# A change to a kernel

A Trainium2 kernel in raw Bass. Each change is traced through the code before it is run; then its result is given, and at the end why.

## The inputs

From the reference program:

~~~python
D_MODEL = 1024
BATCH = 1
SEQ = 256
DEPTH = 2
GRID_W = 64
CTX_LEN = 256
ROPE_THETA = 10000.0
NORM_EPS = 1e-6
SUBLN_EPS = 1e-5
LN_EPS = 1e-5
Q_BLOCK = 128
A_GROUPS = 8
A_WIDTH = D_MODEL // 2
A_GROUP_DIM = A_WIDTH // A_GROUPS
A_CHUNK = 128
B_HEADS = 4
B_HEAD_DIM = 64
B_V_DIM = 2 * B_HEAD_DIM
B_WIDTH = B_HEADS * B_V_DIM
B_QK = B_HEADS * 2 * B_HEAD_DIM
EVEN_IN = 3 * A_WIDTH + 2 * B_QK + 2 * B_WIDTH
EVEN_MIX = A_WIDTH + B_WIDTH
EVEN_SPLITS = (A_WIDTH, 2 * A_WIDTH, 3 * A_WIDTH, 3 * A_WIDTH + B_QK,
               3 * A_WIDTH + 2 * B_QK, 3 * A_WIDTH + 2 * B_QK + B_WIDTH)
C_HEADS = 8
C_NOPE = 128
C_ROPE = 64
C_V = 128
C_Q_RANK = 256
C_KV_RANK = 128
C_WIDTH = C_HEADS * C_V
ODD_IN = C_Q_RANK + C_KV_RANK + C_ROPE + C_WIDTH
ODD_SPLITS = (C_Q_RANK, C_Q_RANK + C_KV_RANK, C_Q_RANK + C_KV_RANK + C_ROPE)
N_EVEN = (DEPTH + 1) // 2
N_ODD = DEPTH // 2
F32 = jnp.float32
GLA_HEADS = 4
GLA_VW = D_MODEL // 2
GLA_DV = GLA_VW // GLA_HEADS
GLA_LORA = 16
def setup_inputs(seed=0):
    out = dict(first_inputs(seed))
    for name, value in second_inputs(seed + 1).items():
        if name != "x":
            out[name + "_2"] = value
    return out
def setup_inputs(seed=0):
    import zlib
    import numpy as np
    out = dict(_drawn_inputs(seed))
    spreads = {}
    factors = {'norm_w': 4.775,
     'ada_b': 3.534,
     'a_bs': 7.172,
     'a_ln_w': 7.886,
     'a_ln_b': 8.0,
     'b_lq1': 4.838,
     'b_lk1': 2.781,
     'b_lq2': 200.0,
     'b_lk2': 4.395,
     'b_subln_w': 6.906,
     'c_q_norm_w': 8.0,
     'c_kv_norm_w': 8.0,
     'gla_a_b_2': 4.827,
     'gla_norm_g_2': 4.761,
     'rwkv_w2_2': 8.0,
     'rwkv_a0_2': 3.099,
     'rwkv_k_k_2': 3.323,
     'rwkv_lnx_g_2': 2.803,
     'rwkv_lnx_b_2': 4.949}
    for name, (base, spread) in spreads.items():
        noise = np.random.default_rng([zlib.crc32(name.encode()), seed]).standard_normal(out[name].shape)
        drawn = base * np.exp(spread * noise) if base else spread * noise
        out[name] = __import__('jax').numpy.asarray(drawn.astype(out[name].dtype))
    for name, factor in factors.items():
        out[name] = (out[name] * factor).astype(out[name].dtype)
    return out
~~~

## The kernel

This version passes the check below. Parts that the changes do not touch are left out, as marked.

~~~python
import math
from contextlib import ExitStack, contextmanager
import numpy as np
import concourse.bass as bass
from concourse import mybir
F32 = mybir.dt.float32
F32R = mybir.dt.float32r
BF16 = mybir.dt.bfloat16
U32 = mybir.dt.uint32
ALU = mybir.AluOpType
ACT = mybir.ActivationFunctionType
AX_X = mybir.AxisListType.X
P = 128
D = 1024
KC = D // P
T = 256
# ... lines 17 to 33 left out
P_H, P_K, P_N = 8, 16, 128
# ... lines 35 to 49 left out
def constants():
    i = np.arange(P)
    tiles = lambda a: np.concatenate([a[:P], a[P:]], -1)
    parts = {
# ... lines 54 to 56 left out
        "iota": np.tile(i, (P, 1)) * 1.0,
# ... lines 58 to 71 left out
    at, off = {}, 0
    for name, a in parts.items():
        at[name] = (off, a.shape[1])
        off += a.shape[1]
    return np.concatenate(list(parts.values()), 1).astype(np.float32), at
def masks():
# ... lines 78 to 87 left out
    at, off = {}, 0
    for name, x in parts.items():
        at[name] = (off, x.shape[1])
        off += x.shape[1]
    return np.concatenate(list(parts.values()), 1).astype(np.uint32), at
# ... lines 93 to 112 left out
    def step(self, ins):
        ins.then_inc(self.sem, 1)
        self.n += 1
        return self.n
    def settle(self, eng, n=None):
        eng.wait_ge(self.sem, self.n if n is None else n)
def spread(ap, axis, n):
    a = ap.unsqueeze(axis)
    shape = list(a.shape)
    shape[axis] = n
    return a.broadcast_to(shape)
# ... lines 124 to 131 left out
        self.bank = [ctx.enter_context(nc.psum_tensor(f"bank{b}", [P, BANK], F32)) for b in range(BANKS)]
# ... lines 133 to 151 left out
    def sb(self, name, shape, dt=F32):
        self.made[name] = self.made.get(name, 0) + 1
        if self.made[name] > 1:
            name = f"{name}_{self.made[name]}"
        return self.ctx.enter_context(self.nc.sbuf_tensor(name, shape, dt))
# ... lines 157 to 289 left out
        before = dict(k.ndrained)
# ... lines 291 to 377 left out
def modulation(k):
# ... lines 379 to 381 left out
    with k.room():
# ... lines 383 to 386 left out
        with nc.Block() as block:
# ... lines 388 to 418 left out
            def _(dve):
# ... lines 420 to 429 left out
                for layer in range(2):
# ... lines 431 to 433 left out
                    S.step(dve.tensor_tensor(mod, bank[:, :, 0, :], spread(k.col("ada_b", 24 * layer, 24), 2, 2), ALU.add))
# ... lines 435 to 438 left out
                    S.step(dve.scalar_tensor_tensor(out=scale, in0=scale, scalar=1.0, in1=spread(k.col("norm_w", 8 * layer, 8), 2, 2),
# ... lines 440 to 561 left out
def rope_axial(eng, k, x, cos, sin, heads, tmp, S=None):
    S = S or k.pool
# ... lines 564 to 568 left out
    for s in range(2):
        for e in range(2):
            S.step(eng.tensor_tensor(t4[:, :, s, e, :], x4[:, :, s, 1 - e, :], spread(s4[:, s, e, :], 1, heads), ALU.mult))
    S.settle(eng)
    x3, t3 = x.rearrange("p (h d) -> p h d", h=heads), tmp.rearrange("p (h d) -> p h d", h=heads)
    S.step(eng.tensor_tensor(x3, x3, spread(cos, 1, heads), ALU.mult))
# ... lines 575 to 583 left out
def spatial_gating(k, proj, wsT, row, const, mix, lam):
# ... lines 585 to 597 left out
    with nc.Block() as block:
# ... lines 599 to 617 left out
        def _(dve):
# ... lines 619 to 629 left out
            def gate(m):
# ... lines 631 to 633 left out
                dve.tensor_tensor(o3, k.bank[m % 2][:, :].rearrange("p (g d) -> p g d", g=A_G),
                                  spread(k.col("a_bs", 0, 8), 2, 64), ALU.add).then_inc(gated, 1)
# ... lines 636 to 668 left out
def diff_attention(k, proj, qT, kT, row, nlam, mix):
# ... lines 670 to 682 left out
    with nc.Block() as block:
# ... lines 684 to 752 left out
        def _(dve):
# ... lines 754 to 790 left out
            for m in range(TC // P):
                out = mix[:, m, A_W:D].rearrange("p (h v) -> p h v", h=B_H)
                S.step(dve.tensor_tensor(out, out, spread(ss[:, B_H * m:B_H * m + B_H], 2, B_V), ALU.mult))
# ... lines 794 to 1161 left out
        k, S = self.k, self.k.dve
# ... lines 1163 to 1206 left out
    project(k, (k.xh, k.xl), T, widths, outs, store, owner, loads=loads)
def recurrent_prepare(k, b, const):
# ... lines 1209 to 1220 left out
    def shift_in(eng, S, x, d, c0, c1):
# ... lines 1222 to 1224 left out
        S.step(eng.tensor_tensor(d[:, c0:c1, :], d[:, c0:c1, :], spread(k.col("mu_rkv", c0, c1 - c0), 2, T), ALU.mult))
        S.settle(eng)
        return eng.tensor_tensor(x[:, c0:c1, :], x[:, c0:c1, :], d[:, c0:c1, :], ALU.add)
    with nc.Block() as block:
# ... lines 1229 to 1293 left out
        def _(dve):
# ... lines 1295 to 1304 left out
            S.step(dve.tensor_tensor(A(gz), k.bank[0][:, :].rearrange("p (f t) -> p f t", f=2),
                                     spread(k.col("gla_a_b", 0, 2), 2, T), ALU.add))
# ... lines 1307 to 1309 left out
            S.step(dve.tensor_tensor(A(b["kk"]), raw[:, 4:8, :], spread(k.col("k_k", 0, 4), 2, T), ALU.mult))
# ... lines 1311 to 1324 left out
            for f in range(2):
                x = b["gla"][:, f, :].rearrange("p (c t) -> p c t", t=CH)
                ins = dve.tensor_tensor(b["gout"][:, f, :].rearrange("p (c t) -> p c t", t=CH),
                                        spread(x[:, :, CH - 1], 2, CH), x, ALU.subtract)
# ... lines 1329 to 1355 left out
            S.step(dve.tensor_tensor(A(t1), A(t1), spread(k.col("k_a", 0, 4), 2, T), ALU.mult))
# ... lines 1357 to 1361 left out
            S.step(dve.tensor_tensor(A(b["rk"]), A(b["rk"]), spread(k.col("r_k", 0, 4), 2, T), ALU.mult))
            dve.wait_ge(exps, 6)
            S.step(dve.scalar_tensor_tensor(out=A(b["at"]), in0=A(b["kk"]), scalar=-1.0, in1=A(b["la"]), op0=ALU.mult, op1=ALU.mult))
# ... lines 1365 to 1375 left out
def chunk_matrices(k, b, mask):
# ... lines 1377 to 1379 left out
    kinds = [("XT", "bt", "at", "joinT1", 8), ("LT", "bt", "at", "before", 8), ("X", "at", "bt", "join1", 8),
             ("MakT", "kt", "at", "before", 8), ("MrbT", "bt", "rt", "upto", 8), ("MrkT", "kt", "rt", "upto", 8),
             ("AT", "gki", "gqi", "upto", 4)]
    jobs = [(kind, m, g) for kind in kinds for m in range(2) for g in range(2)]
    with nc.Block() as block:
# ... lines 1385 to 1392 left out
        def _(act):
            for name in ("XT", "X"):
                act.activation(b[name][:, :, :], spread(k.ident[:, :], 1, 16), ACT.Copy).then_inc(copied, 1)
            act.wait_ge(filled, 1)
            zeros = b["Z"].rearrange("p a b -> p (a b)")[:, 0:P]
            act.activation(b["MrbT"][:, :, :], spread(zeros, 1, 16), ACT.Copy).then_inc(copied, 1)
        @block.tensor
        def _(pe):
            for n, ((_, left, right, _, heads), m, g) in enumerate(jobs):
                fills.wait_free(pe, n)
                r = slice(64 * g, 64 * g + 64)
                for j in range(heads // 2):
                    mm = pe.matmul(fills.bank(n)[:, j * P:j * P + P], b[left][r, j, m * P:m * P + P],
# ... lines 1406 to 1408 left out
        def _(dve):
            for n, ((dst, _, _, which, heads), m, g) in enumerate(jobs):
# ... lines 1411 to 1415 left out
                fills.drain(n, dve.copy_predicated(b[dst][:, u:u + nu, :], spread(mask(which), 1, nu),
# ... lines 1417 to 1420 left out
def invert(k, b, mask):
# ... lines 1422 to 1427 left out
    with nc.Block() as block:
# ... lines 1429 to 1462 left out
        def _(dve):
            for i, m in enumerate(levels):
                for g in range(4):
                    n = 12 * i + 4 + 2 * g
                    fills.wait_full(dve, n + 1)
                    for j, (name, which) in enumerate((("X", f"join{m}"), ("XT", f"joinT{m}"))):
                        fills.drain(n + j, dve.copy_predicated(b[name][:, 4 * g:4 * g + 4, :], spread(mask(which), 1, 4),
# ... lines 1470 to 1473 left out
def recurrences(k, b):
    nc = k.nc
    R, U = k.small_f32[:, 0:512], k.small_f32[:, 512:1024]
# ... lines 1477 to 1484 left out
    with nc.Block() as block:
        k.begin()
        @block.tensor
        def _(pe):
# ... lines 1489 to 1498 left out
            for c in range(T // CH):
# ... lines 1500 to 1503 left out
                for h in range(8):
                    mm = pe.matmul(half(0, 1, h)[r, :], b["at"][rows(h), h // 2, t], b["Z"][rows(h), h // 2, :],
# ... lines 1506 to 1546 left out
        def _(dve):
# ... lines 1548 to 1556 left out
            for c in range(T // CH):
# ... lines 1558 to 1564 left out
                S.step(dve.tensor_tensor(b["S"][:, :, :], b["S"][:, :, :], spread(b["gdec"][:, :, last], 2, P), ALU.mult))
                S.settle(dve)
                dve.wait_ge(s3, 2 * c + 1)
                dve.tensor_tensor(b["S"][:, :, :], b["S"][:, :, :], k.bank[5][:, 0:2 * P].rearrange("p (f e) -> p f e", f=2),
                                  ALU.add).then_inc(s3_out, 1)
# ... lines 1570 to 1573 left out
                dve.tensor_tensor(b["Z"][:, :, :], b["Z"][:, :, :], spread(b["dec"][:, :, last], 2, 64), ALU.mult).then_inc(s3_out, 1)
# ... lines 1575 to 1591 left out
def recurrent_finish(k, b, row, mix):
# ... lines 1593 to 1598 left out
    with nc.Block() as block:
# ... lines 1600 to 1605 left out
        def _(dve):
# ... lines 1607 to 1616 left out
            do(dve.tensor_tensor(flat(y, 64), flat(y, 64), spread(mean[:, :], 2, 64), ALU.subtract))
# ... lines 1618 to 1620 left out
            do(dve.tensor_tensor(flat(y, 64), flat(y, 64), spread(var[:, :], 2, 64), ALU.mult))
            do(dve.tensor_tensor(y[:, :, :], y[:, :, :], spread(row("lnx_g"), 1, 2), ALU.mult))
            do(dve.tensor_tensor(y[:, :, :], y[:, :, :], spread(row("lnx_b"), 1, 2), ALU.add))
            do(dve.tensor_tensor(flat(t, 64), flat(b["v"], 64), spread(b["bonus"][:, :], 2, 64), ALU.mult))
# ... lines 1625 to 1627 left out
        def _(pool):
            S = k.pool
            S.step(pool.tensor_tensor(b["gg"].rearrange("p m (h e) -> p (m h) e", e=G_V), b["gg"].rearrange("p m (h e) -> p (m h) e", e=G_V),
                                      spread(row("gla_g"), 1, 8), ALU.mult))
            pool.wait_ge(gla_rms, 1)
            S.step(pool.tensor_tensor(flat(go, G_V), flat(go, G_V), spread(k.small_f32[:, 40:48], 2, G_V), ALU.mult))
# ... lines 1634 to 1646 left out
def recurrent_layer(k):
# ... lines 1648 to 1655 left out
    with k.room():
# ... lines 1657 to 1667 left out
        with k.room():
            for n, f in (("gdec", 2), ("dec", 4), ("gqi", 2), ("at", 4), ("rt", 4), ("rk", 4)):
# ... lines 1670 to 1740 left out
def rotate_halves(eng, S, x, heads, cos, sin, tmp):
# ... lines 1742 to 1746 left out
    S.step(eng.tensor_tensor(t3, x3, spread(sin, 1, 2 * heads), ALU.mult))
    S.settle(eng)
    S.step(eng.tensor_tensor(x3, x3, spread(cos, 1, 2 * heads), ALU.mult))
# ... lines 1750 to 1830 left out
def sparse_layer(k):
    d = k.d
    with k.room():
        b = {}
        mixT = k.sb("mixT3_hi", [P, S_H, T], F32R), k.sb("mixT3_lo", [P, S_H, T], F32R)
        with k.room():
            n0 = CONST_AT["cosA"][0]
            n1 = CONST_AT["notcausal"][0] + CONST_AT["notcausal"][1]
            cs = k.sb("consts3", [P, n1 - n0])
            def const(name, m=None):
                o, n = CONST_AT[name]
                if m is None:
                    return cs[:, o - n0:o - n0 + n].rearrange("p (m t) -> p m t", m=2)
                return cs[:, o - n0 + m * (n // 2):o - n0 + (m + 1) * (n // 2)]
            for name, shape in (("q", [P, 2, D]), ("kv", [P, 2, 2 * S_D]), ("qi", [P, 2, 512]), ("kw", [P, 2, I_D + I_H]),
                                ("ki2", [P, 2, 2 * I_D]), ("wi", [P, 2, I_H]), ("qT", [P, S_H, T]), ("kT", [P, T]),
                                ("qiT", [P, 4, T]), ("ki2T", [P, T]), ("score", [P, 2, T]), ("bias", [P, 2, T])):
                b[name] = k.sb("s_" + name, shape)
            with k.room():
                norm = LayerNorm(k, ("ffn_g", 0), ("ffn_b", 0), "ffn0", k.sb("ln_work", [P, KC + 2, T]))
                sparse_project(k, b, norm, [(cs[:, :], d["const"][:, n0:n1])])
            with k.room():
                sparse_rotate(k, b, const)
            jobs = []
            for m in range(2):
                t = slice(m * P, m * P + P)
                jobs += [([b["q"][:, m, 512 * g + P * f:512 * g + P * f + P] for f in range(4)], b["qT"][:, 4 * g:4 * g + 4, t]) for g in range(2)]
                jobs += [([b["qi"][:, m, P * f:P * f + P] for f in range(4)], b["qiT"][:, :, t]), ([b["kv"][:, m, 0:S_D]], b["kT"][:, t]),
                         ([b["ki2"][:, m, :]], b["ki2T"][:, t])]
            to_feature_major(k, jobs, "sparse")
            with k.room():
                select_keys(k, b, const)
            def scores_of(pe, unit, out):
                m, h = unit
                return pe.matmul(out, b["qT"][:, h, m * P:m * P + P], b["kT"][:, :], start=True, stop=True)
            def store(dve, u, bank):
                m, h = u
                t = slice(m * P, m * P + P)
                k.dve.step(dve.tensor_copy(mixT[0][:, h, t], bank))
                k.dve.settle(dve)
                return dve.tensor_tensor(mixT[1][:, h, t], bank, mixT[0][:, h, t].bitcast(F32), ALU.subtract)
            with k.room():
                attention(k, [(m, h) for m in range(2) for h in range(S_H)], T, scores_of,
                          lambda u, c: b["kv"][:, c, S_D:2 * S_D], S_D ** -0.5, lambda u: b["bias"][:, u[0], :], store, "sparse")
        project_out(k, mixT, T, to_residual(k), "sparse")
PAIR = 2
STREAM = P_N // PAIR
ROUND = SLOTS
ROUNDS = STREAM // ROUND // 2
STEPS = ROUND * PAIR
POOL_ROUNDS = 5
HALF_J = P_N // 2
GROUP = 4
SMALL = 17 * T
QUART = PART // P
def peer_source(k, layer, side, j):
    if side == "u":
        return k.d["peer_uT"][layer, bass.ds(j, PAIR)].rearrange("j p k i -> p j (k i)")
    return k.d["peer_v_2"][layer].rearrange("(i j) d -> i j d", j=P_N)[:, bass.ds(j, PAIR), :]
def peer_queries(k, qT, norm, loads):
    project(k, (k.xh, k.xl), T, [WB] * 4, lambda b: [("feature", [(0, P), (P, 2 * P)])],
            lambda name, eng, b, i, bank: copy(name, eng, qT[:, 2 * b:2 * b + 2, :], bank[:, :].rearrange("p (h t) -> p h t", h=2)),
            lambda b, i: "dve", norm=norm, loads=loads)
class Peer:
    def __init__(self, k, layer, hidden, qT, keys, iota, iota16):
        self.k, self.layer, self.hidden, self.qT, self.keys, self.iota16 = k, layer, hidden, qT, keys, iota16
        self.o = HALF_J * T
        self.s = self.scratch(2 * 16 * P_N).rearrange("p (m i n) -> p m i n", m=2, i=16)
        self.v16 = self.scratch(512).rearrange("p (m i n) -> p m i n", m=2, i=16)
        self.i16 = self.scratch(512).bitcast(U32).rearrange("p (m i n) -> p m i n", m=2, i=16)
        self.i16f = self.scratch(512).rearrange("p (m i n) -> p m i n", m=2, i=16)
        self.cand = self.scratch(2 * P_H * 256).rearrange("p (m i n) -> p m i n", m=2, i=P_H)
        self.best = self.scratch(256).rearrange("p (m i n) -> p m i n", m=2, i=P_H)
        self.pos = self.scratch(256).bitcast(U32).rearrange("p (m i n) -> p m i n", m=2, i=P_H)
        self.half = self.scratch(512).bitcast(U32).rearrange("p (m s n) -> p m s n", m=2, s=2)
        self.halff = self.scratch(512).rearrange("p (m s n) -> p m s n", m=2, s=2)
        self.pick = self.scratch(P * 16).rearrange("p (i n) -> p i n", n=16)
        self.sums = self.scratch(16).rearrange("p (m n) -> p m n", m=2)
        self.row_of, self.col_of = (self.scratch(256).rearrange("p (m n) -> p m n", m=2) for _ in range(2))
        self.gate = self.scratch(256).rearrange("p (m i n) -> p m i n", m=2, i=P_H)
        self.rest = self.scratch(256)
        self.iota = iota
        self.iota2 = k.sb("iota2", [P, P, 2], BF16)
        self.iota1 = k.sb("iota1", [P, P], BF16)
        at = 0
        def small(*shape):
            nonlocal at
            n = int(np.prod(shape))
            at += n
            return k.small[:, at - n:at]
        fold = lambda view, names, **sizes: view.rearrange("p (" + names + ") -> p " + names, **sizes)
# ... lines 1922 to 1929 stand in the diff
        self.scored, self.copied, self.shifted, self.exped, self.picked, self.turned, self.ready, self.dense, self.applied, \
            self.stored, self.hh_ready, self.hl_ready, self.hot_ready = (k.sem(f"peer_{n}{layer}") for n in (
                "scored", "scores_copied", "shifted", "exped", "picked", "picks_turned", "onehots_ready", "gates_dense",
                "gates_applied", "up_stored", "hidden_hi_ready", "hidden_lo_ready", "column_onehots"))
    def scratch(self, n):
        self.o += n
        assert self.o <= P_N * T - P
        return self.hidden[:, self.o - n:self.o]
    def begin(self):
        k = self.k
        k.begin()
        self.b0, self.h0 = k.taken, k.nparts
        assert k.fed == self.b0 + SLOTS, "the ring is full of the first slots"
        k.taken += 2 * STREAM
        k.nparts += 2 * STREAM * PARTS
        k.free_at += [(k.lo_ready, self.h0 + PARTS * (b + 1)) for b in range(2 * STREAM)]
    def high(self, act, r, s, q):
        k = self.k
        slot = (self.b0 + s) % SLOTS
        if q == 0:
            act.wait_ge(k.landed[slot], r * 16 + 16 * ((self.b0 + s) // SLOTS + 1))
        act.wait_ge(k.consumed, r * (ROUND * PARTS) + (self.h0 + s * PARTS + q - PARTS + 1))
        act.activation(k.hi[q][:, :], k.ring[slot][:, q * PART:q * PART + PART], ACT.Copy).then_inc(k.hi_ready, 1)
    def low(self, eng, r, s, q):
        k = self.k
        slot = (self.b0 + s) % SLOTS
        eng.wait_ge(k.hi_ready, r * (ROUND * PARTS) + (self.h0 + s * PARTS + q + 1))
        eng.tensor_tensor(k.lo[q][:, :], k.ring[slot][:, q * PART:q * PART + PART], k.hi[q][:, :].bitcast(F32),
                          ALU.subtract).then_inc(k.lo_ready, 1)
    def wait_parts(self, pe, r, s, q):
        k = self.k
        pe.wait_ge(k.hi_ready, r * (ROUND * PARTS) + (self.h0 + s * PARTS + q + 1))
        pe.wait_ge(k.lo_ready, r * (ROUND * PARTS) + (self.h0 + s * PARTS + q + 1))
    def scores(self, pe):
        for n in range(8):
            m, g, side = n // 4, (n // 2) % 2, n % 2
            r = slice(64 * side, 64 * side + 64)
            for j in range(4):
                h = 4 * g + j
                mm = pe.matmul(self.k.bank[n][:, j * P:j * P + P], self.qT[r, h, m * P:m * P + P], self.keys[r, h, :], start=True, stop=True)
            mm.then_inc(self.scored, 1)
    def up_column(self, pe, r, s, j):
        k = self.k
        if j == 0:
            pe.wait_ge(self.stored, r * ROUND + (s + 1))
        for q in (2 * j, 2 * j + 1):
            self.wait_parts(pe, r, s, q)
            for c in range(QUART):
                cc = (q % 2) * QUART + c
                w = slice(c * P, c * P + P)
                for n, (a, b) in enumerate(((k.hi, k.xh), (k.hi, k.xl), (k.lo, k.xh))):
                    mm = pe.matmul(k.bank[s][:, j * T:j * T + T], a[q][:, w], b[:, cc, :], start=(cc == 0 and n == 0),
                                   stop=(cc == KC - 1 and n == 2))
            mm.then_inc(k.consumed, 1)
    def down_column(self, pe, r, s, j, first=False, last=False):
        k = self.k
        count = r * STEPS + (s * PAIR + j + 1 - P_N)
        pe.wait_ge(self.hh_ready, count)
        pe.wait_ge(self.hl_ready, count)
        for q in (2 * j, 2 * j + 1):
            self.wait_parts(pe, r, s, q)
            for c in range(QUART):
                cc = (q % 2) * QUART + c
                w = slice(c * P, c * P + P)
                out = k.bank[cc // 2][:, (cc % 2) * T:(cc % 2) * T + T]
                for n, (a, b) in enumerate(((k.hi, self.hh), (k.hi, self.hl), (k.lo, self.hh))):
                    mm = pe.matmul(out, a[q][:, w], b[:, j, :], start=first and cc % 2 == 0 and n == 0,
                                   stop=last and cc % 2 == 1 and n == 2, skip_group_check=True)
            mm.then_inc(k.consumed, 1)
    def dense_gates(self, pe, r, n):
        k = self.k
        g = n % 2
        pe.wait_ge(self.ready, r * STEPS + (n + 1 - HALF_J))
        for t in range(GROUP):
            for part in range(3):
                mm = pe.matmul(k.bank[4 + g][:, t * HALF_J:(t + 1) * HALF_J], self.left[:, g, t, :], self.right[:, g, part, :, t],
                               start=(t == 0 and part == 0), stop=(t == GROUP - 1 and part == 2), skip_group_check=True)
        mm.then_inc(self.dense, 1)
    def turn_picks(self, pe):
        k = self.k
# ... lines 2010 to 2066 left out
            self.high(act, 0, 0, q)
        for n in range(8):
            m, g, side = n // 4, (n // 2) % 2, n % 2
            act.wait_ge(self.scored, n + 1)
            dst = self.s[:, m, :, :].rearrange("p (h c) n -> p h c n", c=2)[:, 4 * g:4 * g + 4, side, :]
            act.activation(dst, k.bank[n][:, :].rearrange("p (h n) -> p h n", h=4), ACT.Copy).then_inc(self.copied if n < 4 else self.stored, 1)
        with act.Fori(0, ROUNDS - 2) as r:
            for s in range(ROUND):
                self.up_slot(act, r, s)
        act.wait_ge(self.shifted, 2)
        act.activation(self.gate, self.gate, ACT.Exp).then_inc(self.exped, 1)
        with act.Fori(0, ROUNDS + 2) as r:
            for s in range(ROUND):
                self.up_slot(act, r + (ROUNDS - 2), s)
        act.wait_ge(self.applied, HALF_J)
        self.hidden_high(act, 2 * ROUNDS, 0)
        with act.Fori(0, ROUNDS - 1) as r:
            for s in range(ROUND):
                self.down_slot(act, r + 2 * ROUNDS, s)
        for s in range(ROUND):
            self.down_slot(act, 3 * ROUNDS - 1, s, gated=s == ROUND - 1)
        with act.Fori(0, ROUNDS - 1) as r:
            for s in range(ROUND):
                self.down_slot(act, r + 3 * ROUNDS, s)
        for s in range(ROUND):
            self.down_slot(act, 4 * ROUNDS - 1, s, last=s == ROUND - 1)
    def select(self, dve):
        k, S = self.k, self.k.dve
        s, v16, i16, i16f, cand, best, pos, half, halff, pick, gate = (
            self.s, self.v16, self.i16, self.i16f, self.cand, self.best, self.pos, self.half, self.halff, self.pick, self.gate)
        def top16(rows, values, indices):
            for i, x in enumerate(rows):
                S.step(dve.max(values(i)[:, 0:8], x))
            S.settle(dve)
            for i, x in enumerate(rows):
                S.step(dve.max_index(indices(i)[:, 0:8], values(i)[:, 0:8], x))
            S.settle(dve)
            for i, x in enumerate(rows):
                S.step(dve.match_replace(x, values(i)[:, 0:8], x, GONE))
            S.settle(dve)
            for i, x in enumerate(rows):
                S.step(dve.max(values(i)[:, 8:16], x))
            S.settle(dve)
            for i, x in enumerate(rows):
                S.step(dve.max_index(indices(i)[:, 8:16], values(i)[:, 8:16], x))
        for m in range(2):
            dve.wait_ge(self.stored if m else self.copied, 4)
            top16([s[:, m, i, :] for i in range(16)], lambda i: v16[:, m, i, :], lambda i: i16[:, m, i, :])
            S.settle(dve)
            S.step(dve.tensor_copy(i16f[:, m, :, :], i16[:, m, :, :]))
            vv = v16[:, m, :, :].rearrange("p (h c) n -> p h c n", c=2)
            S.step(dve.tensor_tensor(cand[:, m, :, :].rearrange("p h (a b) -> p h a b", a=16),
                                     spread(vv[:, :, 0, :], 3, 16), spread(vv[:, :, 1, :], 2, 16), ALU.add))
            S.settle(dve)
            top16([cand[:, m, h, :] for h in range(P_H)], lambda i: best[:, m, i, :], lambda i: pos[:, m, i, :])
            S.settle(dve)
            dve.tensor_tensor(gate[:, m, :, :], best[:, m, :, :], spread(best[:, m, :, 0], 2, 16), ALU.subtract).then_inc(self.shifted, 1)
            p = pos[:, m, :, :].rearrange("p h n -> p (h n)")
            S.step(dve.tensor_single_scalar(half[:, m, 0, :], p, 4, ALU.logical_shift_right))
            S.step(dve.tensor_single_scalar(half[:, m, 1, :], p, 15, ALU.bitwise_and))
            S.settle(dve)
            S.step(dve.tensor_copy(halff[:, m, :, :], half[:, m, :, :]))
            S.settle(dve)
            ii = i16f[:, m, :, :].rearrange("p (h c) n -> p h c n", c=2)
            for side, out in ((0, self.row_of), (1, self.col_of)):
                S.step(dve.tensor_tensor(pick, spread(halff[:, m, side, :], 2, 16), spread(self.iota16, 1, P_H * 16), ALU.is_equal))
                S.settle(dve)
                p4 = pick.rearrange("p (h n) a -> p h n a", h=P_H)
                S.step(dve.tensor_tensor(p4, p4, spread(ii[:, :, side, :], 2, 16), ALU.mult))
                S.settle(dve)
                S.step(dve.tensor_reduce(out[:, m, :], pick, AX_X, ALU.add))
                S.settle(dve)
    def normalise(self, dve):
        S, gate = self.k.dve, self.gate
        dve.wait_ge(self.exped, 1)
        S.step(dve.tensor_reduce(self.sums, gate, AX_X, ALU.add))
        S.settle(dve)
        S.step(dve.reciprocal(self.sums, self.sums))
        S.settle(dve)
        dve.tensor_tensor(gate, gate, spread(self.sums, 3, 16), ALU.mult).then_inc(self.picked, 1)
# ... lines 2147 to 2153 stand in the diff
        S.step(dve.tensor_tensor(self.rest, k.bank[7][:, 0:T], self.gateT[:, 0, :], ALU.subtract))
        S.settle(dve)
        S.step(dve.tensor_copy(self.gateT[:, 1, :], self.rest))
        S.settle(dve)
        S.step(dve.tensor_tensor(self.gateT[:, 2, :], self.rest, self.gateT[:, 1, :], ALU.subtract))
        S.settle(dve)
    def onehots(self, dve, phase, r, n):
        g = n % 2
        at = bass.ds(r * (STEPS * GROUP) + n * GROUP, GROUP)
        if phase or n:
            dve.wait_ge(self.ready, r * STEPS + (phase * HALF_J + n))
        j = self.iota2[:, phase * HALF_J:(phase + 1) * HALF_J, :]
# ... lines 2166 to 2174 stand in the diff
    def apply(self, dve, phase, r, n):
        dve.wait_ge(self.dense, r * STEPS + (phase * HALF_J + n + 1))
        h = self.hidden.rearrange("p (j t) -> p j t", t=T)[:, phase * HALF_J:(phase + 1) * HALF_J, bass.ds(r * (STEPS * GROUP) + n * GROUP, GROUP)]
        gates = self.k.bank[4 + n % 2][:, 0:GROUP * HALF_J].rearrange("p (t j) -> p j t", t=GROUP)
        dve.tensor_tensor(h, h, gates, ALU.mult).then_inc(self.applied, 1)
    def hidden_low(self, dve, r, n):
        dve.wait_ge(self.hh_ready, r * STEPS + (n + 1))
        dve.tensor_tensor(self.hl[:, n % 2, :], self.hidden[:, bass.ds(r * (STEPS * T) + n * T, T)], self.hh[:, n % 2, :].bitcast(F32),
                          ALU.subtract).then_inc(self.hl_ready, 1)
    def low_block(self, dve, r, n):
        for q in range(2 * (n % PAIR), 2 * (n % PAIR) + 2):
            self.low(dve, r + n // STEPS, n % STEPS // PAIR, q)
    def gate_step(self, dve, phase, r, n, last=False):
        if not last:
            self.onehots(dve, phase, r, n + 1)
        self.low_block(dve, r + (phase + 1) * ROUNDS, n + 1)
        if phase == 0:
            dve.wait_ge(self.stored, ROUND + STREAM // 2)
        self.apply(dve, phase, r, n)
    def vector(self, dve):
        k = self.k
        k.dve.step(dve.tensor_copy(self.iota1[:, :], self.iota))
        k.dve.step(dve.tensor_copy(self.iota2[:, :, :], spread(self.iota, 2, 2)))
        self.select(dve)
        dve.wait_ge(k.lo_ready, self.h0 + POOL_ROUNDS * ROUND * PARTS)
        with dve.Fori(POOL_ROUNDS, ROUNDS - 2) as r:
            for n in range(STEPS):
                self.low_block(dve, r, n)
        for n in range(STEPS):
            self.low_block(dve, ROUNDS - 2, n)
            if n == 1:
                self.normalise(dve)
        for n in range(STEPS):
            self.low_block(dve, ROUNDS - 1, n)
            if n == PAIR + 1:
                self.split_gates(dve)
                self.onehots(dve, 0, 0, 0)
        self.low_block(dve, ROUNDS, 0)
        with dve.Fori(0, ROUNDS - 1) as r:
            for n in range(STEPS):
                self.gate_step(dve, 0, r, n)
        for n in range(STEPS):
            self.gate_step(dve, 0, ROUNDS - 1, n, n == STEPS - 1)
        self.onehots(dve, 1, 0, 0)
        self.hidden_low(dve, 0, 0)
        with dve.Fori(0, ROUNDS - 1) as r:
            for n in range(STEPS):
                self.gate_step(dve, 1, r, n)
                self.hidden_low(dve, r, n + 1)
        for n in range(STEPS):
            self.gate_step(dve, 1, ROUNDS - 1, n, n == STEPS - 1)
            self.hidden_low(dve, ROUNDS - 1, n + 1)
        with dve.Fori(0, ROUNDS - 1) as r:
            for n in range(STEPS):
                self.low_block(dve, r + 3 * ROUNDS, n + 1)
                self.hidden_low(dve, r + ROUNDS, n + 1)
        for n in range(STEPS - 1):
            self.low_block(dve, 4 * ROUNDS - 1, n + 1)
            self.hidden_low(dve, 2 * ROUNDS - 1, n + 1)
        y = k.y
        for q in range(KC // 2):
            at = slice(2 * q, 2 * q + 2)
            k.dve.step(dve.tensor_tensor(y[:, at, :], k.xh[:, at, :].bitcast(F32), k.xl[:, at, :].bitcast(F32), ALU.add))
        k.dve.settle(dve)
        dve.wait_ge(k.consumed, self.h0 + 4 * ROUNDS * ROUND * PARTS)
        for q in range(KC // 2):
            at = slice(2 * q, 2 * q + 2)
            k.dve.step(dve.scalar_tensor_tensor(out=y[:, at, :], in0=y[:, at, :], scalar=DN_ALPHA,
                                                in1=k.bank[q][:, :].rearrange("p (c t) -> p c t", c=2), op0=ALU.mult, op1=ALU.add))
    def gpsimd(self, pool):
        with pool.Fori(0, POOL_ROUNDS) as r:
            for s in range(ROUND):
                for q in range(PARTS):
                    self.low(pool, r, s, q)
    def load_slot(self, sync, side, r, s, j):
        k = self.k
        slot = (self.b0 + s) % SLOTS
        sync.wait_ge(k.lo_ready, r * (ROUND * PARTS) + (self.h0 + PARTS * (s + 1) - ROUND * PARTS))
        sync.dma_start(k.ring[slot][:, :].rearrange("p (j n) -> p j n", j=PAIR), peer_source(k, self.layer, side, j)).then_inc(k.landed[slot], 16)
    def sync(self, sync):
        with sync.Fori(0, 2 * ROUNDS - 1) as r:
            for s in range(ROUND):
                self.load_slot(sync, "u", r + 1, s, r * STEPS + (STEPS + PAIR * s))
        with sync.Fori(0, 2 * ROUNDS) as r:
            for s in range(ROUND):
                self.load_slot(sync, "v", r + 2 * ROUNDS, s, r * STEPS + PAIR * s)
        self.k.fed += 2 * STREAM - SLOTS
        self.k.feed(sync, 2 * STREAM)
def peer_layer(k, layer):
    nc, d = k.nc, k.d
    c = lambda name: d["const"][:, CONST_AT[name][0]:CONST_AT[name][0] + CONST_AT[name][1]]
    with k.room():
        iota16 = k.sb("iota16", [P, 16])
        hidden = k.sb("hidden", [P, P_N * T])
        iota = hidden[:, P_N * T - P:P_N * T]
        view = lambda o, n, t=T: hidden[:, o * t:(o + n) * t].rearrange("p (a b) -> p a b", a=n)
        qT, keys = view(0, P_H), view(2 * P_H, P_H, P_N)
        norm = LayerNorm(k, ("mix_g", 8 * layer), ("mix_b", 8 * layer), f"mix{layer}", view(HALF_J, KC + 2))
        peer_queries(k, qT, norm, [(iota, c("iota")), (iota16[:, :], c("iota16")), (keys, d["sub_keysT"][:, layer])])
        peer = Peer(k, layer, hidden, qT, keys, iota, iota16[:, :])
        with nc.Block() as block:
            peer.begin()
            @block.tensor
            def _(pe):
                peer.tensor(pe)
# ... lines 2280 to 2309 left out
def second_block(k, out):
    nc = k.nc
    k.small = k.sb("small", [P, SMALL], BF16)
    k.small_f32 = k.small.bitcast(F32)
# ... lines 2314 to 2402 left out
~~~

## The check

Each version is built for the chip and then run in the instruction-level simulator with its race detector on. The run must end, and the outputs must be finite and agree with the reference within bounds. A version can fail by a data race, a semaphore race, a deadlock, NaN or inf, wrong values, a read of memory that it has not written, or a refusal by the build. The simulator fills memory that was never written with NaN and refuses most reads of bytes that still belong to an earlier tile. The race detector takes semaphore waits and drains, with what follows from them, as order. Queue order serves between TensorE's matmuls and transposes, except in the row-tile case below; on another engine it does not order a compute instruction's write after an earlier compute instruction's read, whatever the distance. It also counts as data races, when nothing orders them, two engines on one PSUM bank and 32-partition quadrant, reads included; two matmuls from different row tiles of one tiling mode into one bank and quadrant; and two Pool instructions in which different Q7 cores both read or both write the same 16 partitions, the cores being counted from each operand's start partition. A wait on an engine's compute instruction covers its earlier compute instructions. Most reads of SBUF or PSUM bytes last written under another tensor's name are refused, padding included.

## Change 1, to the kernel above

~~~diff
--- before.py
+++ after.py
@@ -1922,8 +1922,7 @@
         self.left = fold(small(2, GROUP, P), "g t i", g=2, t=GROUP)
         self.right = fold(small(2, 3, HALF_J, GROUP), "g q j t", g=2, t=GROUP, q=3)
         self.hot = fold(small(HALF_J, GROUP), "j t", t=GROUP)
-        self.rowT = fold(small(T, 2), "t c", c=2)
-        self.colT = small(T)
+        self.rowT, self.colT = small(T), small(T)
         self.gateT = fold(small(3, T), "q t", q=3)
         self.hh = k.sb("hidden_hi", [P, 2, T], F32R)
         self.hl = k.sb("hidden_lo", [P, 2, T], F32R)
@@ -2147,7 +2146,7 @@
     def split_gates(self, dve):
         k, S = self.k, self.k.dve
         dve.wait_ge(self.turned, 1)
-        S.step(dve.tensor_copy(self.rowT[:, :, :], spread(k.bank[6][:, 0:T], 2, 2)))
+        S.step(dve.tensor_copy(self.rowT[:, :], k.bank[6][:, 0:T]))
         S.step(dve.tensor_copy(self.colT[:, :], k.bank[6][:, T:2 * T]))
         S.step(dve.tensor_copy(self.gateT[:, 0, :], k.bank[7][:, 0:T]))
         S.settle(dve)
@@ -2166,9 +2165,7 @@
         hot = self.hot.rearrange("p j (a c) -> p j a c", c=2)
         col = self.colT[:, at].rearrange("p (a c) -> p a c", c=2)
         dve.tensor_tensor(hot, spread(j, 2, GROUP // 2), spread(col, 1, HALF_J), ALU.is_equal).then_inc(self.hot_ready, 1)
-        left = self.left[:, g, :, :].rearrange("p t (a c) -> p t a c", c=2)
-        i = self.iota1.rearrange("p (a c) -> p a c", c=2)
-        dve.tensor_tensor(left, spread(i, 1, GROUP), spread(self.rowT[:, at, :], 2, P // 2), ALU.is_equal)
+        dve.tensor_tensor(self.left[:, g, :, :], spread(self.iota1[:, :], 1, GROUP), spread(self.rowT[:, at], 2, P), ALU.is_equal)
         dve.wait_ge(self.hot_ready, r * STEPS + (phase * HALF_J + n + 1))
         dve.tensor_tensor(self.right[:, g, :, :, :], spread(self.hot[:, :, :], 1, 3), spread(self.gateT[:, :, at], 2, HALF_J),
                           ALU.mult).then_inc(self.ready, 1)
~~~

### Trace

1. Hunks, in order.
   - Hunk 1: `rowT` shrinks from `small(T, 2)` folded to [P, 256, 2] to a flat `small(T)`, [P, 256] bf16. `colT` follows it, so `colT` and `gateT` move inside `k.small`.
   - Hunk 2: the copy from PSUM bank 6 columns 0:256 into `rowT` loses its doubling broadcast.
   - Hunk 3: the one-hot compare into `self.left[:, g, :, :]` goes from pair-split 4-D views to 3-D views of `left`, `iota1` and `rowT`. No semaphore line changes.

2. Hunk 1, layout. `small` adds `n` to `at` and returns `k.small[:, at - n:at]`.
   - `left` takes 2·4·128 = 1024 elements, 0..1024.
   - `right` takes 2·3·64·4 = 1536, to 2560.
   - `hot` takes 64·4 = 256, to 2816.
   - Before: `rowT` 512 to 3328, `colT` 256 to 3584, `gateT` 768 to 4352 = 17·256, exactly `SMALL`.
   - After: `rowT` 2816..3072, `colT` 3072..3328, `gateT` 3328..4096. These views leave the last 256 elements unused.
   
   All offsets are even element counts, so each bf16 start is a multiple of 2 bytes, the element alignment the Trainium skill's SBUF page requires. The assignment `self.rowT, self.colT = small(T), small(T)` evaluates left to right, giving two disjoint slices. Space closes.

3. Do the moved bytes get written, under this name, before the first read? All three views are slices of the one `k.small`. `split_gates` writes every element of `rowT` (256 from `bank[6][:, 0:T]`), of `colT` (256 from `T:2 * T`) and of `gateT` 0, 1 and 2, with `S.settle(dve)` after the first group and after each later one. The only printed reads are in `onehots`, first called as `self.onehots(dve, 0, 0, 0)` directly after `self.split_gates(dve)`. No view of `Peer` reaches 4096..4352 any more in printed lines. Lines 2010 to 2066 are left out, but the printed `turn_picks` header and the wait on `turned` place its result in banks 6 and 7.

4. Hunk 2. `dve.tensor_copy(self.rowT[:, :], k.bank[6][:, 0:T])` has shapes [128, 256] on both sides, with one PSUM input into SBUF, which VectorE may do. `dve.wait_ge(self.turned, 1)` still precedes it. The count of `S.step` calls stays the same, so later `settle` values hold. Are the values exact in bf16? Row picks are indices 0..127, whole numbers within eight significant bits, and the old copy stored them in bf16 too.

5. Hunk 3, shapes. `self.left[:, g, :, :]` is [128, 4, 128].
   - `spread(self.iota1[:, :], 1, GROUP)`: [128, 128] becomes [128, 1, 128], broadcast to [128, 4, 128].
   - `spread(self.rowT[:, at], 2, P)`: [128, 4] becomes [128, 4, 1], broadcast to [128, 4, 128].
   
   All agree. Element (t, i) is `iota1[i] == rowT[t]`, which is what the old version computed: there i = 2a + c and both copies of `rowT` held the same value. The dynamic `at` slices a flat 256-element view just as `self.colT[:, at]` does in the line above.
   
   Index range: first trip r=0, n=0 gives 0..4. With STEPS = SLOTS·2, r·(STEPS·4) + 4n runs over HALF_J = 64 groups, and the last is 252..256. Inside 256.

6. Operand legality. Both inputs and the output are SBUF, bf16, starting at partition 0, so no quadrant mismatch arises. A stride-0 innermost input rules out the 2×_1P mode, whose condition is step ±1 on every tensor; the Trainium skill's VectorE page gives 1× as working for any stride. That costs time only. `iota1` is written in `vector` by `k.dve.step(...)` before `select`, whose `S.settle(dve)` calls wait for it.

7. Ordering on `left`. Does the slower write race PE?
   - Read after write: the compare has no increment, but the later `right` write carries `.then_inc(self.ready, 1)`, and `dense_gates` waits `ready` n+1. A wait on an engine's compute instruction covers its earlier compute instructions.
   - Write after read: for n = 2 the write to g = 0 follows `apply(0)`, because `gate_step(0)` ends in `apply(0)`, which waits `dense` ≥ 1, the matmuls that read g = 0. `gate_step(1)` then issues `onehots(2)`.
   - Phase change: `onehots(1, 0, 0)` follows `apply(0, …, 63)`, `dense` ≥ 64.
   - On the engine itself, `dve.wait_ge(self.ready, …n)` orders against the prior `left` write.
   
   Closed by counts untouched in the diff.

8. `hot` and `right`. `hot` is still written before `left`, and `dve.wait_ge(self.hot_ready, …)` still stands between it and `right`. `gateT[:, :, at]` keeps its [3, 256] fold at the new offset. PE reads `self.left[:, g, t, :]`, whose layout did not move.

9. Weighing. The riskiest new access is the `left` compare with `spread(self.rowT[:, at], 2, P)`; the full 256-column copy plus `S.settle(dve)` in `split_gates` covers its source, and the `dense` wait in `apply` covers its destination. No fault was met; what is lost is only a faster VectorE mode. The forecast is a pass.

Verdict before the run: it passes the check (chance of passing: 96 in 100).

### Result

The version passed the check. It also gave the right result on a Trainium2 chip.

## Why change 1 passed

A near version failed with a data race:

~~~text
RaceCondition: Single-core race (core 0)
WRITE(hidden) without proper synchronization with prior op READ(hidden) which is DVE instruction #1521, but this WRITE is only synchronized with DVE instructions through #1515.
Prior Instruction I-14220 : DVE TensorTensor out=[dt.bfloat16@small_set:[[4352, 128], [1, 512]]] in=[dt.float32@hidden_set+32640:[[32768, 128], [0, 4], [1, 128]], dt.bfloat16@small_set+2816:[[4352, 128], [1, 4], [0, 128]]] op=AluOpType.is_equal 
[cut]
~~~

From that version to this one:

~~~diff
--- before.py
+++ after.py
@@ -1912,4 +1912,5 @@
         self.iota = iota
         self.iota2 = k.sb("iota2", [P, P, 2], BF16)
+        self.iota1 = k.sb("iota1", [P, P], BF16)
         at = 0
         def small(*shape):
@@ -2165,5 +2166,5 @@
         col = self.colT[:, at].rearrange("p (a c) -> p a c", c=2)
         dve.tensor_tensor(hot, spread(j, 2, GROUP // 2), spread(col, 1, HALF_J), ALU.is_equal).then_inc(self.hot_ready, 1)
-        dve.tensor_tensor(self.left[:, g, :, :], spread(self.iota, 1, GROUP), spread(self.rowT[:, at], 2, P), ALU.is_equal)
+        dve.tensor_tensor(self.left[:, g, :, :], spread(self.iota1[:, :], 1, GROUP), spread(self.rowT[:, at], 2, P), ALU.is_equal)
         dve.wait_ge(self.hot_ready, r * STEPS + (phase * HALF_J + n + 1))
         dve.tensor_tensor(self.right[:, g, :, :, :], spread(self.hot[:, :, :], 1, 3), spread(self.gateT[:, :, at], 2, HALF_J),
@@ -2190,4 +2191,5 @@
     def vector(self, dve):
         k = self.k
+        k.dve.step(dve.tensor_copy(self.iota1[:, :], self.iota))
         k.dve.step(dve.tensor_copy(self.iota2[:, :, :], spread(self.iota, 2, 2)))
         self.select(dve)
~~~

The risky point is what the rewritten compare reads beside `rowT`. The plain iota sits in `hidden[:, P_N * T - P:P_N * T]`, offset 32640, inside up-projection column 127, which the kernel fills later. The new compare takes `self.iota1[:, :]` instead: a separate bf16 tensor from `k.sb("iota1", [P, P], BF16)`, filled by the first `tensor_copy` in `vector` before `select`. `select` settles after it, and its increments of `shifted` follow both copies; ACT's `act.wait_ge(self.shifted, 2)` stands before its last up rounds.

The near version kept `spread(self.iota, 1, GROUP)`. Its message names that read: a DVE `is_equal` with input `hidden_set+32640` and `small_set+2816`, the start of `rowT`, whose offset step 2 counted right. The later WRITE to `hidden` was ordered only through DVE #1515, not #1521. The writer is not printed; likely it is ACT's store of the last up column in `up_slot`, which is left out. The flagged read takes `rowT` from its first element, so it is the compare in `onehots(dve, 0, 0, 0)` or in `onehots(dve, 1, 0, 0)`. The numbers fit the second: after the last `low` of an up column come `apply`, two `low`s of the first down slot, `apply`, the `hot` compare and this compare, which is six instructions from #1515 to #1521. The printed wait on `stored` in phase 0 asks only for `ROUND + STREAM // 2`, so up stores can still be outstanding there.

The deciding rule comes from the check and the message: a compute instruction's write needs a wait or an explicit drain, or what follows from them, that covers the earlier read. Moving to `iota1` removes the late read. On a chip the near version (not run there) would likely also compare against up-projection values in phase 1. The new broadcasts compare the same values as before.

The trace in hindsight. Step 6 decided it, by finding that `iota1` is written in `vector` and settled in `select`; steps 3 and 7 closed `rowT` and `left`. The trace did not ask why the operand must not be `self.iota`, so the main risk was closed without being named. Step 3 is false in "The only printed reads are in `onehots`": `split_gates` also reads `gateT[:, 0, :]` and `gateT[:, 1, :]`, each after a settle, so its conclusion stands. Step 3's "place its result in banks 6 and 7" rested on left-out lines for the writer; only the reads of that result are printed. The pass settles that doubt for this run. The offset 2816 for `rowT` agrees with the message.

To carry over. When a compare or broadcast operand is rewritten late in a kernel, check whether its constant lives in a buffer that another phase overwrites, and whether a wait orders that overwrite after the last read.
